# A change to a kernel

A Trainium2 kernel in raw Bass. Each change is traced through the code before it is run; then its result is given, and at the end why.

## The inputs

From the reference program:

~~~python
D_MODEL = 1024
BATCH = 1
SEQ = 1024
DEPTH = 2
DEC_BATCH = 8
DEC_SEQ = 4
PAST_LEN = 1024
PAGE_SIZE = 128
N_A = max(1, DEPTH // 2)
N_B = DEPTH - N_A
A_KDIM = 128
A_HEADS = D_MODEL // A_KDIM
A_VDIM = D_MODEL // A_HEADS
A_HK = A_HEADS * A_KDIM
A_HV = A_HEADS * A_VDIM
HGRN_CHUNK = 64
SB_HEAD_DIM = 64
SB_HEADS = D_MODEL // SB_HEAD_DIM
SB_HD = SB_HEADS * SB_HEAD_DIM
SB_BLOCK = 128
SB_BIAS_INIT = -6.0
D_FF = ((8 * D_MODEL // 3 + 255) // 256) * 256
PLE_DIM = 256
EPS = 1e-6
kernel_name = "yoco_hgrn2_stickbreaking_step"
_drawn_inputs = setup_inputs
def setup_inputs(seed: int = 0) -> dict:
    key = jax.random.key(seed)
    ks = jax.random.split(key, 32)
    n_pages = PAST_LEN // PAGE_SIZE
    n_used = DEC_BATCH * n_pages
    n_pool = n_used + n_used // 4
    f32 = jnp.float32
    def nrm(k, shape, scale=1.0):
        return jax.random.normal(k, shape, f32) * scale
    def gain(k, shape):
        return 1.0 + 0.02 * jax.random.normal(k, shape, f32)
    perm = jax.random.permutation(ks[0], n_pool).astype(jnp.int32)
    page_table = perm[:n_used].reshape(DEC_BATCH, n_pages)
    return {
        "x_prompt": nrm(ks[1], (BATCH, SEQ, D_MODEL)),
        "x_sample": nrm(ks[2], (DEC_BATCH, DEC_SEQ, D_MODEL)),
        "p_prompt": nrm(ks[3], (DEPTH, BATCH, SEQ, PLE_DIM)),
        "p_sample": nrm(ks[4], (DEPTH, DEC_BATCH, DEC_SEQ, PLE_DIM)),
        "state_hgrn": nrm(ks[5], (N_A, DEC_BATCH, A_HEADS, A_KDIM, A_VDIM), 0.3),
        "cache_k": nrm(ks[6], (n_pool, PAGE_SIZE, SB_HEADS, SB_HEAD_DIM)),
        "cache_v": nrm(ks[7], (n_pool, PAGE_SIZE, SB_HEADS, SB_HEAD_DIM)),
        "page_table": page_table,
        "a_lb": nrm(ks[8], (N_A + 1, A_HK), 0.1),
        "w_a_in": nrm(ks[9], (N_A, D_MODEL, 2 * A_HK + 2 * A_HV), D_MODEL ** -0.5),
        "g_a_onorm": gain(ks[10], (N_A, A_HV)),
        "w_a_o": nrm(ks[11], (N_A, A_HV, D_MODEL), A_HV ** -0.5),
        "g_kv": gain(ks[12], (D_MODEL,)),
        "w_kv": nrm(ks[13], (D_MODEL, 2 * SB_HD), D_MODEL ** -0.5),
        "w_b_q": nrm(ks[14], (N_B, D_MODEL, SB_HD), D_MODEL ** -0.5),
        "w_b_o": nrm(ks[15], (N_B, SB_HD, D_MODEL), SB_HD ** -0.5),
        "sb_bias": SB_BIAS_INIT + nrm(ks[24], (N_B, SB_HEADS), 0.1),
        "g_mix": gain(ks[16], (DEPTH, D_MODEL)),
        "g_ffn": gain(ks[17], (DEPTH, D_MODEL)),
        "w_ffn_in": nrm(ks[18], (DEPTH, D_MODEL, 2 * D_FF), D_MODEL ** -0.5),
        "w_ffn_out": nrm(ks[19], (DEPTH, D_FF, D_MODEL), D_FF ** -0.5),
        "g_ple": gain(ks[20], (DEPTH, D_MODEL)),
        "w_ple_in": nrm(ks[21], (DEPTH, PLE_DIM, D_MODEL), PLE_DIM ** -0.5),
        "w_ple_gate": nrm(ks[22], (DEPTH, D_MODEL, D_MODEL), D_MODEL ** -0.5),
        "g_final": gain(ks[23], (D_MODEL,)),
    }
def setup_inputs(seed=0):
    import zlib
    import numpy as np
    out = dict(_drawn_inputs(seed))
    spreads = {}
    factors = {'g_a_onorm': 5.338,
     'g_kv': 8.235,
     'sb_bias': 64.0,
     'g_mix': 2.714,
     'g_ffn': 3.393,
     'g_ple': 64.0,
     'g_final': 8.468,
     'w_b_q': 8.0,
     'w_b_o': 8.0}
    for name, (base, spread) in spreads.items():
        noise = np.random.default_rng([zlib.crc32(name.encode()), seed]).standard_normal(out[name].shape)
        drawn = base * np.exp(spread * noise) if base else spread * noise
        out[name] = __import__('jax').numpy.asarray(drawn.astype(out[name].dtype))
    for name, factor in factors.items():
        out[name] = (out[name] * factor).astype(out[name].dtype)
    return out
~~~

## The kernel

This version passes the check below. Parts that the changes do not touch are left out, as marked.

~~~python
from contextlib import ExitStack, contextmanager
import numpy as np
import concourse.bass as bass
from concourse import mybir
F32 = mybir.dt.float32
F32R = mybir.dt.float32r
BF16 = mybir.dt.bfloat16
I32 = mybir.dt.int32
ALU = mybir.AluOpType
ACT = mybir.ActivationFunctionType
AX_X = mybir.AxisListType.X
P = 128
D = 1024
KT = D // P
TP = 1024
NB, QS = 8, 4
TS = NB * QS
T = TP + TS
G = 3
GW = T // G
# ... lines 21 to 25 left out
HEADS_B = 16
PAIRS = HEADS_B // 2
HD = 64
NPG = 8
POOLPG = 80
EPS = 1e-6
SLAB = 8 * P
TILES_A = TP // P
# ... lines 34 to 36 left out
XQ, XK, XQD, XKD = NL, NL + 1, NL + 2, NL + 3
NX = NL + 4
GRP = 256
BIG = 1e30
KRING = 4
VRING = 4
N_A = HEADS_A * 6
N_F = FT * 3
N_P = KT * 2
N_KV = 16
N_Q = 8
N_O = 8
BEFORE = N_A + N_F + N_P + N_KV + N_Q
NSLAB = BEFORE + N_O + N_F + N_P
# ... lines 51 to 56 left out
class Count:
    def __init__(self):
        self.n = 0
        self.off = 0
    def up(self, k=1):
        self.n += k
        return self.n + self.off
    def at(self):
        return self.n + self.off
# ... lines 66 to 68 left out
        c.off = i * k
# ... lines 70 to 74 left out
        c.off = 0
def turns(eng, reps, peel, **counts):
    for t in range(peel):
        yield t
    with eng.Fori(peel, reps) as i, looped(i - peel, reps - peel, **counts):
        yield i
def wait(eng, sem, value):
    if isinstance(value, int) and value <= 0:
        return
    eng.wait_ge(sem, value)
def yoco_step(nc, wstream, xT, pT, state, kT_cache, v_cache, table, lbT, gains, g_on, sb_bias,
              yT, st_prompt, st_sample, kT_out, vT_out):
    with ExitStack() as ctx:
        def sb(name, shape, dt=F32):
            return ctx.enter_context(nc.sbuf_tensor(name, shape, dt))
        def sem(name):
            return ctx.enter_context(nc.semaphore(name))
        h_scratch = nc.dram_tensor("h_scratch", [P, KT, T], F32, kind="Internal").ap()
        qT_scratch = nc.dram_tensor("qT_scratch", [D, T], F32, kind="Internal").ap()
        psum = ctx.enter_context(nc.psum_tensor("psum", [P, 8, 512], F32))
        bank = [psum[:, i, :] for i in range(8)]
        h = sb("h", [P, KT, T])
        xh = sb("xh", [P, KT, T], F32R)
        xl = sb("xl", [P, KT, T], F32R)
        raw = sb("raw", [P, 2, SLAB])
        wh = sb("wh", [P, 2, SLAB], F32R)
        wl = sb("wl", [P, 2, SLAB], F32R)
        ah = sb("ah", [P, 2, T], F32R)
        al = sb("al", [P, 2, T], F32R)
        rstd = sb("rstd", [P, T])
        ident = sb("ident", [P, P])
        ones = sb("ones", [P, P])
        gain = sb("gain", [P, 8, KT])
        gon = sb("gon", [P, HEADS_A])
        lbr = sb("lbr", [P, 2, KT])
        lb = sb("lb", [P, KT])
        omlb = sb("omlb", [P, KT])
        biasB = sb("biasB", [P, HEADS_B])
# ... lines 113 to 119 stand in the diff
                self.at, self.place, self.size = 0, work if place is None else place, size
            def take(self, *shape):
                n = int(np.prod(shape))
                v = self.place[:, self.at:self.at + n]
                self.at += n
                assert self.at <= self.size, (self.at, self.size)
                if len(shape) == 2:
                    return v.rearrange("p (a b) -> p a b", a=shape[0])
                if len(shape) == 3:
                    return v.rearrange("p (a b c) -> p a b c", a=shape[0], b=shape[1])
                return v
# ... lines 131 to 134 left out
        split_go = sem("split_go")
        split_hi = sem("split_hi")
        w_ready = sem("w_ready")
        w_used = sem("w_used")
        unit_done = sem("unit_done")
# ... lines 140 to 174 left out
        a_ready = sem("a_ready")
        p_in = sem("p_in")
        stg_out = [sem("stg_out0"), sem("stg_out1")]
        y_done = sem("y_done")
# ... lines 179 to 198 stand in the diff
        tb_in = sem("tb_in")
        q_in = sem("q_in")
        pg_k = [sem(f"pg_k{i}") for i in range(KRING)]
        pg_v = [sem(f"pg_v{i}") for i in range(VRING)]
# ... lines 203 to 221 left out
        X = w.take(NX, GRP)
# ... lines 223 to 229 left out
        S = w.take(P)
        S0 = w.take(NB, P)
        dec = w.take(16)
        bmask = w.take(NB)
        maskA = sb("maskA", [P, NL + 1, P], BF16)
        reset = sb("reset", [P, T], BF16)
        w = Carve()
        sq = w.take(KT, GW)
        ssq = w.take(G, GW)
        gate_s = w.take(T)
        up_s = w.take(T)
# ... lines 241 to 253 stand in the diff
        bcol = w.take(PAIRS * 2 * QS)
        zer = w.take(P)
        suf = w.take(NPG, 64)
        szx = w.take(NPG + 1, 64)
        hw = Carve(h[:, :, :].rearrange("p k t -> p (k t)"), KT * T)
        kpg = hw.take(KRING, D)
        ssp = hw.take(NPG + 1, 64)
# ... lines 261 to 271 stand in the diff
        U_P0 = U_F0 + KT * 6
        U_KV = U_P0 + 16 * G
        U_Q = U_KV + KT * G
        U_O = U_Q + KT * G
# ... lines 276 to 278 left out
        def cols(g):
            return slice(g * GW, (g + 1) * GW)
        def flat(ap):
            return ap.bitcast(F32)
# ... lines 283 to 286 left out
        def _(sp):
            sp.dma_start(h[:, :, :], xT.rearrange("(k p) t -> p k t", p=P)).then_inc(s_xload, 16)
            n = Count()
            def load_slab(slot):
                i = n.up()
                wait(sp, w_ready, i - 2)
                src = wstream[bass.ds(i - 1, 1), :, :].rearrange("o p c -> (o p) c")
                sp.dma_start(raw[:, slot, :], src).then_inc(landed[slot], 16)
# ... lines 295 to 299 left out
            sp.wait_ge(rstd_done, 4 * G)
            sp.wait_ge(x_ready, 4 * G * KT)
            sp.wait_ge(xh_done, 4 * G * KT)
            sp.dma_start(h_scratch, h[:, :, :]).then_inc(h_away, 16)
            sp.dma_start(tbl[0:1, :], table).then_inc(tb_in, 16)
            sp.wait_ge(stg_out[0], 16 * 12)
            sp.wait_ge(stg_out[1], 16 * 12)
            for dst, src in ((qs_, qT_scratch), (kn[:, :, :], kT_out), (vnT, vT_out)):
                sp.dma_start(dst, src.rearrange("(j p) t -> p j t", p=P)[:, :, TP:T]).then_inc(q_in, 16)
            sp.wait_ge(h_away, 16)
            sp.wait_ge(tb_in, 16)
            def page(kind, m, p):
                ring, free, came, dst, src = ((KRING, kpg_free, pg_k, kpg, kT_cache) if kind == "k" else
                                              (VRING, vpg_free, pg_v, vpg, v_cache))
                phys = sp.value_load(tbl[0:1, bass.ds(m, 1)], min_val=0, max_val=POOLPG - 1)
# ... lines 315 to 344 stand in the diff
            sp.wait_ge(y_done, KT)
            sp.dma_start(yT.rearrange("(k p) t -> p k t", p=P), h[:, :, :]).then_inc(y_out, 16)
            sp.wait_ge(y_out, 16)
        @block.gpsimd
        def _(pool):
            own = Count()
            def did(ins):
                ins.then_inc(s_const, 1)
                pool.wait_ge(s_const, own.up())
            did(nc.gpsimd.memset(ident[:, :], 0.0))
            did(nc.gpsimd.affine_select(out=ident[:, :], in_=ident[:, :], compare_op=ALU.not_equal, fill=1.0,
                                        base=0, pattern=[[-1, P]], channel_multiplier=1))
# ... lines 357 to 383 left out
            def split(slot):
                i = n.up()
                arrived = ((n.n - 1) // 2 + 1) * 16 + n.off * 8
                pool.wait_ge(landed[slot], arrived)
                wait(pool, w_used, i - 1 if not isinstance(i, int) or i > 2 else 0)
                pool.sem_inc(split_go, 1)
                nc.gpsimd.tensor_copy(wh[:, slot, :], raw[:, slot, :]).then_inc(split_hi, 1)
                pool.wait_ge(split_hi, i)
                nc.gpsimd.tensor_tensor(wl[:, slot, :], raw[:, slot, :], flat(wh[:, slot, :]), ALU.subtract)\
                    .then_inc(w_ready, 1)
            split(0)
            split(1)
            pairs = BEFORE // 2 - 1
            with pool.Fori(0, pairs) as i, looped(i, pairs, n=(n, 2)):
                split(0)
# ... lines 399 to 405 stand in the diff
            for m, val, fill in ((mnew, 1.0, 0.0), (lnew, BIG, -BIG)):
                m3 = m.rearrange("p (b q) -> p b q", b=NB)
                did(nc.gpsimd.memset(m, val))
                did(nc.gpsimd.affine_select(out=m3, in_=m3, compare_op=ALU.is_ge, fill=fill, base=0,
                                            pattern=[[-QS, NB], [0, QS]], channel_multiplier=1))
                did(nc.gpsimd.affine_select(out=m3, in_=m3, compare_op=ALU.is_ge, fill=fill, base=-1,
                                            pattern=[[QS, NB], [1, QS]], channel_multiplier=-1))
            did(nc.gpsimd.memset(zer, 0.0))
# ... lines 414 to 419 stand in the diff
                split(1)
        @block.scalar
        def _(act):
            own, sqs, nsums = Count(), Count(), Count()
            units = Count()
            def did(ins):
                ins.then_inc(aself, 1)
                act.wait_ge(aself, own.up())
# ... lines 428 to 430 left out
            act.dma_start(biasB[:, :], sb_bias.broadcast_to([P, HEADS_B])).then_inc(s_cload, 16)
# ... lines 432 to 436 left out
            def norm(gi):
                for g in range(G):
# ... lines 439 to 442 left out
                    wait(act, ssq_done, i - 1)
# ... lines 444 to 452 left out
            forget, decays, exponents, kts, outs, osums, vts, states, heads, vtoks, ons = [Count() for _ in range(11)]
# ... lines 454 to 456 left out
            def tile_copies(rows, at, fresh):
                i = kts.up()
                act.wait_ge(pe_kt, i)
                wait(act, pe_u, i - 1)
                nc.scalar.activation(kdt[0:rows, :], bank[5][0:rows, 0:P], ACT.Copy).then_inc(kd_tok, 1)
                act.wait_ge(pe_o, outs.up())
                if fresh:
                    wait(act, on_done, ons.up() - 1)
                nc.scalar.activation(o_s[:, at:at + rows], bank[7][:, at:at + rows], ACT.Copy).then_inc(o_copied, 1)
# ... lines 466 to 479 left out
            def mix(head):
                wait(act, s_out, (heads.up() - 1) * 32)
                act.dma_start(S0, state[bass.ds(head, 1), :, :, :].rearrange("o p b v -> (o p) b v")).then_inc(s0_in, 16)
# ... lines 483 to 488 left out
                nc.scalar.activation(dec[:, TILES_A:16], ga[:, TP + QS - 1:T:QS], ACT.Exp).then_inc(e_done, 1)
# ... lines 490 to 501 left out
                act.dma_start(st_prompt[bass.ds(head, 1), :, :].rearrange("o p v -> (o p) v"), S).then_inc(s_out, 16)
# ... lines 503 to 507 left out
            for i in turns(
                    act, rounds, 1, own=(own, 5), fo=(forget, 1), de=(decays, 1), ex=(exponents, 5), kt=(kts, 9),
                    ou=(outs, 9), os=(osums, 5), vt=(vts, 9), st=(states, TILES_A + 2), he=(heads, 1), on=(ons, 5),
# ... lines 511 to 522 left out
            def ffn(gi):
                act.wait_ge(unit_free, units.at())
                norm(gi)
                with act.Fori(0, FT // 2) as i, looped(i, FT // 2, un=(units, 60), pr=(prods, 6)):
                    for buf in range(2):
                        gate_groups(ACT.Silu)
                        for g in range(G):
                            act.wait_ge(a_prod, prods.up())
                            nc.scalar.activation(ah[:, buf, cols(g)], up_s[:, cols(g)], ACT.Copy).then_inc(a_hi, 1)
                        units.up(G)
                    units.up(2 * KT * G)
            def ple(gi, layer):
                act.wait_ge(unit_free, units.at())
                act.dma_start(praw, pT[bass.ds(layer, 1), :, :, :].rearrange("o p k t -> (o p) k t")).then_inc(p_in, 16)
                norm(gi)
                act.wait_ge(p_in, 16 * ples.up())
                nc.scalar.activation(ah[:, :, :], praw, ACT.Copy).then_inc(a_hi, 1)
# ... lines 540 to 557 left out
            staged(qT_scratch)
            assert units.n == U_Q
            act.preload_act_table_set("natural_log_exp_and_others")
            mins, las, avs, seqs, ats = [Count() for _ in range(5)]
            act.wait_ge(maskd, 1)
            for half in range(2):
                act.wait_ge(pe_vn, half + 1)
                nc.scalar.activation(vn[0:TS, half * 512:(half + 1) * 512], bank[4 + half][0:TS, :], ACT.Copy)\
                    .then_inc(vn_done, 1)
            for j in turns(act, PAIRS, 1, own=(own, 16), mi=(mins, 16), la=(las, 16), av=(avs, 16), se=(seqs, 1),
# ... lines 568 to 575 stand in the diff
                        lb_ = wt[:, it % 3, 0:L]
                        act.wait_ge(min_done, mins.up())
                        did(nc.scalar.activation(lb_, lb_, ACT.Exp))
                        nc.scalar.activation(lb_, lb_, ACT.Ln, bias=c_one[:, 0:1]).then_inc(sp_in, 1)
                    if it == SX_STEP + 1:
                        act.wait_ge(sx_done, seq)
                        nc.scalar.activation(szl[:, 0:NPG, :], szl[:, 0:NPG, :], ACT.Exp)
                        nc.scalar.activation(szl[0:TS, NPG, :], szl[0:TS, NPG, :], ACT.Exp).then_inc(sl_exp, 1)
                        act.wait_ge(sl_exp, seq)
                        nc.scalar.activation(szl[:, 0:NPG, :], szl[:, 0:NPG, :], ACT.Ln, bias=c_one[:, 0:1])
                        nc.scalar.activation(szl[0:TS, NPG, :], szl[0:TS, NPG, :], ACT.Ln, bias=c_one[0:TS, 0:1])\
                            .then_inc(sl_done, 1)
                    if it == SA_STEP:
                        act.wait_ge(sla, seq)
                        nc.scalar.activation(szl[:, 0:NPG, :], szl[:, 0:NPG, :], ACT.Exp)
                        nc.scalar.activation(szl[0:TS, NPG, :], szl[0:TS, NPG, :], ACT.Exp).then_inc(sexp, 1)
                    if 1 <= it < 17:
                        n = it - 1
                        a = wt[:, n % 3, 0:P * (n // 2 + 1)]
                        act.wait_ge(la_done, las.up())
# ... lines 596 to 616 stand in the diff
            act.wait_ge(unit_free, units.at())
            assert units.n == U_P1
            norm(None)
            act.wait_ge(s_out, HEADS_A * 32)
# ... lines 621 to 623 left out
        def _(dve):
            own, units = Count(), Count()
            xhs, sqs, rst = Count(), Count(), Count()
            def did(ins):
                ins.then_inc(dself, 1)
                dve.wait_ge(dself, own.up())
            dve.wait_ge(s_cload, 64)
            did(nc.vector.tensor_tensor(lb[:, :], lbr[:, 0, :], lbr[:, 1, :], ALU.subtract))
            def evac(dst):
                for g in range(G):
                    dve.wait_ge(unit_done, units.up())
                    nc.vector.tensor_tensor(dst[:, cols(g)], bank[g][:, 0:GW], rstd[:, cols(g)], ALU.mult)\
                        .then_inc(unit_free, 1)
            def add_to_h(n):
                for g in range(G):
                    dve.wait_ge(unit_done, units.up())
                    nc.vector.tensor_tensor(h[:, n, cols(g)], h[:, n, cols(g)], bank[g][:, 0:GW], ALU.add)\
                        .then_inc(unit_free, 1)
            def norm(gi):
                wait(dve, unit_free, units.at())
# ... lines 644 to 654 left out
            ins_, exps, levs, us, os_, oc, orst_, heads, vts, gs, souts, fgs, ons = [Count() for _ in range(13)]
# ... lines 656 to 679 left out
            def operands(at, width, levels):
# ... lines 681 to 687 left out
                for slot, src in ((XQ, qa), (XK, ka), (XQD, qa), (XKD, ka)):
                    last = nc.vector.tensor_tensor(X[:, slot, 0:width], X[:, slot, 0:width], src[:, at:at + width],
                                                   ALU.mult)
                last.then_inc(xg_ready, 1)
            def scores(tile):
                for half, bk in ((0, 3), (1, 4)):
                    dve.wait_ge(pe_lev, levs.up())
                    nc.vector.tensor_tensor(prod[:, 3 * half:3 * half + 3, :],
                                            bank[bk][:, 0:3 * P].rearrange("p (l t) -> p l t", l=3),
                                            maskA[:, 3 * half:3 * half + 3, :], ALU.mult).then_inc(lev_free, 1)
# ... lines 698 to 784 left out
            for i in turns(
                    dve, rounds, 1, own=(own, 18), un=(units, 36), ins=(ins_, 4), ex=(exps, 6), le=(levs, 17), us=(us, 9),
# ... lines 787 to 792 left out
            def ffn(gi):
                norm(gi)
                with dve.Fori(0, FT // 2) as i, looped(i, FT // 2, un=(units, 60), ga=(gates, 6), hi=(his, 6)):
                    for buf in range(2):
# ... lines 797 to 803 left out
                        for g in range(G):
                            dve.wait_ge(a_hi, his.up())
                            nc.vector.tensor_tensor(al[:, buf, cols(g)], up_s[:, cols(g)], flat(ah[:, buf, cols(g)]),
                                                    ALU.subtract).then_inc(a_ready, 1)
# ... lines 808 to 810 left out
            def ple(gi):
                norm(gi)
                dve.wait_ge(a_hi, his.up())
                nc.vector.tensor_tensor(al[:, :, :], praw, flat(ah[:, :, :]), ALU.subtract).then_inc(a_ready, 1)
                with dve.Fori(0, KT) as n, looped(n, KT, un=(units, 6), ga=(gates, 3), own=(own, 3)):
                    evac(gate_s)
                    for g in range(G):
                        dve.wait_ge(gate_act, gates.up())
                        dve.wait_ge(unit_done, units.up())
# ... lines 820 to 823 left out
            def stage_tiles(scale):
                for i in turns(dve, KT // 2, 1, un=(units, 2 * G), ti=(tiles, 2)):
                    for s in range(2):
                        t = tiles.up()
                        for g in range(G):
                            dve.wait_ge(unit_done, units.up())
                            if g == 0:
                                wait(dve, stg_out[s], ((tiles.n - 1) // 2) * 16 + tiles.off * 8)
# ... lines 832 to 834 left out
            ple(G_PLE0)
            norm(G_KV)
            stage_tiles(1.0)
            stage_tiles(1.0)
# ... lines 839 to 845 stand in the diff
            for hh in range(2):
                r = slice(hh * HD, (hh + 1) * HD)
                nc.vector.tensor_copy(qblk[r, :, :, hh * QS:(hh + 1) * QS],
                                      qs_[r, :, :].rearrange("p j (b q) -> p j b q", b=NB))
            nc.vector.tensor_copy(bcol.rearrange("p (h q) -> p h q", q=QS),
                                  biasB[:, :].rearrange("p (h o) -> p h o", o=1).broadcast_to([P, HEADS_B, QS]))\
                .then_inc(qblk_done, 1)
            dve.wait_ge(qblk_done, 1)
            dve.wait_ge(pe_vn, 2)
            def scores_of(n):
# ... lines 856 to 864 stand in the diff
                            .broadcast_to([TS, HEADS_B, QS])
                        nc.vector.tensor_tensor(szl[:, 0:NPG, :], szx[:, 0:NPG, :],
                                                bank[7].rearrange("p (g c) -> p g c", g=NPG), ALU.subtract)
                        did(nc.vector.tensor_tensor(szl[new, NPG, :], szx[new, NPG, :], bank[3][new, 0:64],
                                                    ALU.subtract))
                        an = szl[new, NPG, :].rearrange("p (h q) -> p h q", q=QS)
                        nc.vector.tensor_tensor(an, an, lm, ALU.min).then_inc(sla, 1)
                    if it < 16:
                        i = zs.up()
                        dve.wait_ge(pe_z, i)
                        wait(dve, pe_at, i - 3)
# ... lines 876 to 878 left out
                    if 1 <= it < 17:
                        n = it - 1
                        L = P * (n // 2 + 1)
                        z, item = scores_of(n), wt[:, n % 3, 0:L]
                        bias = biasB[:, bass.ds(2 * j + n % 2, 1)]
                        dve.wait_ge(sp_in, sps.up())
                        did(nc.vector.scalar_tensor_tensor(item, z, bias, item, ALU.add, ALU.max))
                        did(nc.vector.tensor_tensor_scan(tb_[:, 0:L][:, ::-1], item[:, ::-1], item[:, ::-1], 0.0,
# ... lines 887 to 899 stand in the diff
                                                bcol.rearrange("p (o c) -> p o c", o=1).broadcast_to([P, NPG, 64]),
                                                ALU.add)
                        did(nc.vector.tensor_tensor(szx[new, NPG, :], bank[1][new, 0:64], bcol[new, :], ALU.add))
# ... lines 903 to 905 left out
                    if it == SX_STEP + 2:
                        dve.wait_ge(sl_done, seq)
# ... lines 908 to 914 left out
                        for pg in range(NPG - 2, -1, -1):
                            dve.wait_ge(suf_step, sufs.at())
                            nc.vector.tensor_tensor(suf[:, pg, :], suf[:, pg + 1, :], ssp[:, pg + 1, :], ALU.add)\
                                .then_inc(suf_step, 1)
                            sufs.up()
                    if it == STEPS - 1:
                        dve.wait_ge(sav, seq)
                        ov = bank[7][:, 0:64].rearrange("p (j e q) -> p j e q", e=2, q=QS)
                        for hh in range(2):
                            r = slice(hh * HD, (hh + 1) * HD)
                            did(nc.vector.tensor_copy(xh[r, :, bass.ds(j * QS + TP, QS)], ov[r, :, hh, :]))
                        for hh in range(2):
                            r = slice(hh * HD, (hh + 1) * HD)
# ... lines 928 to 938 stand in the diff
            ffn(G_FFN1)
            ple(G_PLE1)
            norm(None)
# ... lines 942 to 945 left out
        def _(pe):
            slabs, units, xs, norms = Count(), Count(), Count(), Count()
            mm = nc.tensor.matmul
            def slab():
                pe.wait_ge(w_ready, slabs.up())
# ... lines 951 to 953 left out
            def unit_start():
                wait(pe, unit_free, units.up() - G)
# ... lines 956 to 963 left out
            def product_x(n_tiles_k=KT):
                slot = slab()
                for g in range(G):
                    unit_start()
                    for k in range(KT):
                        last = exact(bank[g][:, 0:GW], slot, k, xh[:, k, cols(g)], xl[:, k, cols(g)], k == 0, k == KT - 1)
                    last.then_inc(unit_done, 1)
            def product_a(slot, tile, buf, first=True, last=True):
                for g in range(G):
                    unit_start()
                    exact(bank[g][:, 0:GW], slot, tile, ah[:, buf, cols(g)], al[:, buf, cols(g)], True, True)\
                        .then_inc(unit_done, 1)
            def norm(x=True):
                for g in range(G):
                    pe.wait_ge(ssq_done, norms.up())
                    mm(bank[4 + g][:, 0:GW], ones[:, :], ssq[:, g, :], start=True, stop=True).then_inc(nsum_done, 1)
# ... lines 980 to 983 left out
            groups, levs, kts, us, outs, heads, sds, ons, vts, atts, osqs, vtk = [Count() for _ in range(12)]
            osum = Count()
            def level_scores(c):
                ts = slice(c % 2 * P, c % 2 * P + P)
                for half, bk in ((0, 3), (1, 4)):
                    wait(pe, lev_free, levs.up() - 2)
                    for l in range(3 * half, 3 * half + 3):
                        lhs, rhs = (X[:, l, ts], X[:, l, ts]) if l < NL else (X[:, XK, ts], X[:, XQ, ts])
                        last = mm(bank[bk][:, (l % 3) * P:(l % 3 + 1) * P], lhs, rhs, start=True, stop=True)
                    last.then_inc(pe_lev, 1)
            def keys_transposed(c, rows):
                at = c % 2 * P
                i = kts.up()
                wait(pe, kd_tok, i - 1)
                nc.tensor.transpose(bank[5][0:rows, 0:P], X[:, XKD, at:at + rows], ident[:, :]).then_inc(pe_kt, 1)
            def tile_output(c):
# ... lines 1000 to 1002 left out
                mm(bank[6][:, 0:P], kdt[:, :], vtok[:, c, :], start=True, stop=True).then_inc(pe_u, 1)
                pe.wait_ge(att_done, atts.up())
                wait(pe, o_copied, outs.up() - 1)
                wait(pe, orstd_done, osqs.at())
                o = bank[7][:, at:at + P]
                mm(o, S, X[:, XQD, at:at + P], start=True, stop=False)
                mm(o, vtok[:, c, :], att[:, :], start=False, stop=True).then_inc(pe_o, 1)
            def output_sums(width):
                pe.wait_ge(osq_done, osqs.up())
                wait(pe, orstd_done, osqs.at() - 1)
                mm(bank[7][:, GRP:GRP + width], ones[:, :], prod.rearrange("p l t -> p (l t)")[:, 0:width],
                   start=True, stop=True).then_inc(pe_osum, 1)
            def v_transposed():
                pe.wait_ge(unit_free, units.at())
                for c in range(TILES_A + 1):
                    rows = P if c < TILES_A else TS
                    wait(pe, v_tok_done, vtk.up() - 2)
                    nc.tensor.transpose(bank[5 + c % 2][0:rows, 0:P], tv[:, c * P:c * P + rows], ident[:, :])\
                        .then_inc(pe_vt, 1)
            def mix(ahead):
# ... lines 1023 to 1046 left out
                pe.wait_ge(s0_in, heads.up() * 16)
# ... lines 1048 to 1050 left out
                for b in range(NB):
                    last = mm(o[:, QS * b:QS * b + QS], S0[:, b, :], X[:, XQD, QS * b:QS * b + QS], start=False,
                              stop=(b == NB - 1))
                last.then_inc(pe_o, 1)
                mm(bank[3][:, :], kdt[0:TS, :], vb[:, 0:4, :], start=True, stop=True)
                mm(bank[4][:, :], kdt[0:TS, :], vb[:, 4:8, :], start=True, stop=True).then_inc(pe_u, 1)
# ... lines 1057 to 1062 left out
                for half in range(2):
                    slot = slab()
# ... lines 1065 to 1070 left out
            for i in turns(
                    pe, rounds, 1, sl=(slabs, 6), un=(units, 36), gr=(groups, 5), le=(levs, 17), kt=(kts, 9), us=(us, 9),
                    ou=(outs, 9), he=(heads, 1), sd=(sds, 10), on=(ons, 5), vt=(vts, 9), at=(atts, 9), os=(osqs, 5),
# ... lines 1074 to 1077 left out
            def ffn():
                norm()
                with pe.Fori(0, FT // 2) as i, looped(i, FT // 2, sl=(slabs, 6), un=(units, 60), ar=(ars, 6)):
                    for _ in range(4):
                        product_x()
                    for buf in range(2):
                        slot = slab()
# ... lines 1085 to 1087 left out
            def ple():
                norm()
                pe.wait_ge(a_ready, ars.up())
                with pe.Fori(0, KT) as i, looped(i, KT, sl=(slabs, 2), un=(units, 6)):
                    product_x()
                    slot = slab()
                    for g in range(G):
                        unit_start()
                        for k in range(PK):
                            last = exact(bank[g][:, 0:GW], slot, k, ah[:, k, cols(g)], al[:, k, cols(g)], k == 0,
                                         k == PK - 1)
                        last.then_inc(unit_done, 1)
# ... lines 1100 to 1110 left out
            pairs, zs, ats, avs, vpgs = [Count() for _ in range(5)]
            tr = nc.tensor.transpose
            pe.wait_ge(unit_free, units.at())
            pe.wait_ge(q_in, 48)
            for j in range(PAIRS):
                last = tr(bank[4 + j // 4][0:TS, j % 4 * P:(j % 4 + 1) * P], vnT[:, j, :], ident[:, :])
                if j % 4 == 3:
                    last.then_inc(pe_vn, 1)
# ... lines 1119 to 1121 left out
            for b in turns(pe, PAIRS, 1, pa=(pairs, 1), zs=(zs, 16), at=(ats, 16), av=(avs, 16), vp=(vpgs, 8)):
                seq = pairs.up()
                def sample_scores(pages):
                    for pg in pages:
                        pe.wait_ge(pg_k[pg % KRING], (pg // KRING + 1) * 16 + b * (NPG // KRING * 16))
                        for jj in range(PAIRS):
                            at = pg * 64 + jj * 8
# ... lines 1129 to 1180 stand in the diff
                    if it in PAGE_STEPS:
                        if it == 0:
                            wait(pe, so_done, seq - 1)
                        sample_scores(PAGE_STEPS[it])
                    if it == SX_STEP - 1:
                        for jj in range(PAIRS):
                            last = mm(bank[1][0:TS, jj * 8:jj * 8 + 8], kn[:, jj, :],
                                      qblk[:, jj, bass.ds(b, 1), :].rearrange("p o c -> p (o c)"), start=True, stop=True)
                        last.then_inc(sz_done, 1)
# ... lines 1190 to 1198 left out
                    if SA_STEP < it <= SA_STEP + NPG:
                        pg = it - SA_STEP - 1
                        if pg == 0:
                            pe.wait_ge(sexp, seq)
                            mm(bank[7][:, 0:64], zer, szl[:, 0, :], start=True, stop=False)
                        pe.wait_ge(pg_v[pg % VRING], (pg // VRING + 1) * 16 + b * (NPG // VRING * 16))
                        for jj in range(PAIRS):
                            last = mm(bank[7][:, jj * 8:jj * 8 + 8], vslot(pg % VRING)[:, jj * P:(jj + 1) * P],
                                      szl[:, pg, jj * 8:jj * 8 + 8], start=False, stop=False)
                        last.then_inc(vpg_free, 1)
                        vpgs.up()
                        if pg == NPG - 1:
                            for jj in range(PAIRS):
# ... lines 1212 to 1222 stand in the diff
            ple()
            norm(False)
def kernel(x_prompt, x_sample, p_prompt, p_sample, state_hgrn, cache_k, cache_v, page_table, a_lb, w_a_in,
           g_a_onorm, w_a_o, g_kv, w_kv, w_b_q, w_b_o, sb_bias, g_mix, g_ffn, w_ffn_in, w_ffn_out, g_ple,
# ... lines 1227 to 1238 left out
    at = [0]
# ... lines 1240 to 1294 left out
    outs = {
# ... lines 1296 to 1316 left out
~~~

## The check

Each version is built for the chip and then run in the instruction-level simulator with its race detector on. The run must end, and the outputs must be finite and agree with the reference within bounds. A version can fail by a data race, a semaphore race, a deadlock, NaN or inf, wrong values, a read of memory that it has not written, or a refusal by the build. The simulator fills memory that was never written with NaN and refuses most reads of bytes that still belong to an earlier tile. The race detector takes semaphore waits and drains, with what follows from them, as order. Queue order serves between TensorE's matmuls and transposes, except in the row-tile case below; on another engine it does not order a compute instruction's write after an earlier compute instruction's read, whatever the distance. It also counts as data races, when nothing orders them, two engines on one PSUM bank and 32-partition quadrant, reads included; two matmuls from different row tiles of one tiling mode into one bank and quadrant; and two Pool instructions in which different Q7 cores both read or both write the same 16 partitions, the cores being counted from each operand's start partition. A wait on an engine's compute instruction covers its earlier compute instructions. Most reads of SBUF or PSUM bytes last written under another tensor's name are refused, padding included.

## Change 1, to the kernel above

~~~diff
--- before.py
+++ after.py
@@ -113,7 +113,7 @@
         c_eps = sb("c_eps", [P, 1])
         c_one = sb("c_one", [P, 1])
         c_epsv = sb("c_epsv", [P, 1])
-        WORK = 12900
+        WORK = 12880
         work = sb("work", [P, WORK])
         class Carve:
             def __init__(self, place=None, size=WORK):
@@ -179,20 +179,22 @@
         y_out = sem("y_out")
         h_away = sem("h_away")
         h_back = [sem(f"h_back{k}") for k in range(KT)]
-        pair_in = sem("pair_in")
+        kq_in = sem("kq_in")
+        kq_hi = sem("kq_hi")
+        kq_split = sem("kq_split")
+        v_in = sem("v_in")
         pe_v8 = sem("pe_v8")
-        v8_done = sem("v8_done")
+        v8_hi = sem("v8_hi")
+        v8_lo = sem("v8_lo")
         pe_z = sem("pe_z")
         min_done = sem("min_done")
         sp_in = sem("sp_in")
         la_done = sem("la_done")
         aexp = sem("aexp")
         pe_at = sem("pe_at")
-        at_act = sem("at_act")
-        at_dve = sem("at_dve")
+        at_hi = sem("at_hi")
+        at_lo = sem("at_lo")
         pe_av = sem("pe_av")
-        av_done = sem("av_done")
-        pe_ot = sem("pe_ot")
         o_hi = sem("o_hi")
         o_lo = sem("o_lo")
         maskd = sem("maskd")
@@ -241,13 +243,13 @@
         praw = w.take(PK, T)
         stage = w.take(2, T)
         w = Carve()
-        qc, kc, vc = w.take(TP), w.take(TP), w.take(TP)
-        v8 = w.take(KT, P)
+        vc = w.take(TP)
+        v8h, v8l = [sb(n, [P, KT, P], F32R)[:, :, :] for n in ("v8h", "v8l")]
         wt = w.take(3, TP)
         tb_ = w.take(TP)
-        aT = w.take(TP)
-        o_t = w.take(KT, P)
-        negm = w.take(P)
+        aTh, aTl = al[:, 0, 0:TP], al[:, 1, 0:TP]
+        negm = sb("negm", [P, P], BF16)
+        ident_b = sb("ident_b", [P, P], BF16)
         triP = w.take(P)
         mnew = w.take(TS)
         lnew = w.take(TS)
@@ -261,11 +263,14 @@
         szl = hw.take(NPG + 1, 64)
         vpg = hw.take(VRING - 1, D)
         vlast = w.take(D)
-        qblk = sb("qblk", [P, PAIRS, NB, 2 * QS])
-        vn = sb("vn", [TS, D])
+        qblk = w.take(PAIRS, NB, 2 * QS)
+        vn = w.take(D)
         qs_, _, vnT = [tb_[:, i * PAIRS * TS:(i + 1) * PAIRS * TS].rearrange("p (a b) -> p a b", a=PAIRS)
                          for i in range(3)]
-        kn = sb("kn", [P, PAIRS, TS])
+        kn = w.take(PAIRS, TS)
+        k_hi = [wh[:, e, :] for e in range(2)]
+        k_lo = [wl[:, e, :] for e in range(2)]
+        q_hl = [ah[:, e, 0:TP] for e in range(2)]
         tbl = sb("tbl", [1, NB * NPG], I32)
         U_A = HEADS_A * 36
         U_F0 = U_A + FT * 30
@@ -315,30 +320,44 @@
                 wait(sp, free, m - ring + 1)
                 sp.dma_start(vslot(p % ring) if kind == "v" else dst[:, p % ring, :],
                              src[bass.ds(phys, 1), :, :].rearrange("o p c -> (o p) c")).then_inc(came[p % ring], 16)
+            heads = Count()
+            def load_head(j, e):
+                wait(sp, kq_split, heads.up() - 1)
+                for slot, src in ((0, kT_out), (1, qT_scratch)):
+                    for half in range(2):
+                        sp.dma_start(raw[half * HD:(half + 1) * HD, slot, :], src[bass.ds(j * P + e * HD, HD), 0:TP])\
+                            .then_inc(kq_in, 16)
+            def load_v(j):
+                wait(sp, pe_v8, j)
+                sp.dma_start(vc, vT_out[bass.ds(j * P, P), 0:TP]).then_inc(v_in, 16)
+            sp.wait_ge(w_ready, BEFORE)
+            load_head(0, 0)
             for m in range(KRING):
                 page("k", m, m)
-            for j in turns(sp, PAIRS - 1, 1):
-                wait(sp, pe_z, j * 16)
-                for dst, src in ((qc, qT_scratch), (kc, kT_out), (vc, vT_out)):
-                    sp.dma_start(dst, src[bass.ds(j * P, P), 0:TP]).then_inc(pair_in, 16)
+            for j in turns(sp, PAIRS - 1, 1, he=(heads, 2)):
+                load_v(j)
+                load_head(j, 1)
                 for m in range(KRING, NPG):
                     page("k", j * NPG + m, m)
                 for m in range(NPG):
                     page("v", j * NPG + m, m)
+                load_head(j + 1, 0)
                 for m in range(NPG, NPG + KRING):
                     page("k", j * NPG + m, m)
             j = PAIRS - 1
-            sp.wait_ge(pe_z, j * 16)
-            for dst, src in ((qc, qT_scratch), (kc, kT_out), (vc, vT_out)):
-                sp.dma_start(dst, src[bass.ds(j * P, P), 0:TP]).then_inc(pair_in, 16)
+            load_v(j)
+            load_head(j, 1)
             for m in range(KRING, NPG):
                 page("k", j * NPG + m, m)
             for m in range(NPG):
                 page("v", j * NPG + m, m)
+            sp.wait_ge(kq_split, HEADS_B)
+            load_slab(0)
+            load_slab(1)
             sp.wait_ge(sav, NB)
             for k in range(KT):
                 sp.dma_start(h[:, k, :], h_scratch[:, k, :]).then_inc(h_back[k], 16)
-            rest = (NSLAB - BEFORE) // 2
+            rest = (NSLAB - BEFORE) // 2 - 1
             with sp.Fori(0, rest) as i, looped(i, rest, n=(n, 2)):
                 load_slab(0)
                 load_slab(1)
@@ -399,7 +418,8 @@
                 split(1)
             pool.wait_ge(stg_out[0], 16 * 12)
             pool.wait_ge(stg_out[1], 16 * 12)
-            for m, val, fill, base in ((negm, 0.0, -BIG, -1), (triP, 1.0, 0.0, 0)):
+            did(nc.gpsimd.tensor_copy(ident_b[:, :], ident[:, :]))
+            for m, val, fill, base in ((negm[:, :], 0.0, -BIG, -1), (triP, 1.0, 0.0, 0)):
                 did(nc.gpsimd.memset(m, val))
                 did(nc.gpsimd.affine_select(out=m, in_=m, compare_op=ALU.is_ge, fill=fill, base=base,
                                             pattern=[[-1, P]], channel_multiplier=1))
@@ -414,6 +434,26 @@
             did(nc.gpsimd.memset(suf[:, NPG - 1, :], 0.0))
             did(nc.gpsimd.memset(qblk[:, :, :, :], 0.0))
             pool.sem_inc(maskd, 1)
+            pool.wait_ge(unit_done, U_Q)
+            heads = Count()
+            def split_head(j, e):
+                i = heads.up()
+                pool.wait_ge(kq_in, 64 * i)
+                if not isinstance(j, int) or j > 0:
+                    pool.wait_ge(pe_z, j * 16 - 1 + e)
+                pool.sem_inc(split_go, 1)
+                nc.gpsimd.tensor_copy(q_hl[e], raw[:, 1, :])
+                nc.gpsimd.tensor_copy(k_hi[e], raw[:, 0, :]).then_inc(kq_hi, 1)
+                pool.wait_ge(kq_hi, 2 * i - 1)
+                low = slice(HD, P)
+                nc.gpsimd.tensor_tensor(q_hl[e][low, :], raw[low, 1, :], flat(q_hl[e][low, :]), ALU.subtract)\
+                    .then_inc(kq_hi, 1)
+                pool.wait_ge(kq_hi, 2 * i)
+                nc.gpsimd.tensor_tensor(k_lo[e], raw[:, 0, :], flat(k_hi[e]), ALU.subtract).then_inc(kq_split, 1)
+            for j in turns(pool, PAIRS, 1, he=(heads, 2)):
+                split_head(j, 0)
+                split_head(j, 1)
+            pool.wait_ge(pe_z, 16 * PAIRS)
             rest = (NSLAB - BEFORE) // 2
             with pool.Fori(0, rest) as i, looped(i, rest, n=(n, 2)):
                 split(0)
@@ -568,8 +608,8 @@
                            at=(ats, 16)):
                 seq = seqs.up()
                 act.wait_ge(pe_v8, seq)
-                nc.scalar.activation(v8, psum[:, 4:6, :].rearrange("p a (b c) -> p (a b) c", c=P), ACT.Copy)\
-                    .then_inc(v8_done, 1)
+                nc.scalar.activation(v8h, psum[:, 4:6, :].rearrange("p a (b c) -> p (a b) c", c=P), ACT.Copy)\
+                    .then_inc(v8_hi, 1)
                 for it in range(STEPS):
                     if it < 16:
                         L = P * (it // 2 + 1)
@@ -596,21 +636,19 @@
                         nc.scalar.activation(a, a, ACT.Exp).then_inc(aexp, 1)
                     if 2 <= it < 18:
                         n = it - 2
-                        L = min(P * (n // 2 + 1), 512)
+                        L = P * (n // 2 + 1)
                         i = ats.up()
                         act.wait_ge(pe_at, i)
                         wait(act, pe_av, i - 1)
-                        nc.scalar.activation(aT[:, 0:L], bank[4][:, 0:L], ACT.Copy).then_inc(at_act, 1)
+                        nc.scalar.activation(aTh[:, 0:L], psum[:, 4:6, :].rearrange("p a b -> p (a b)")[:, 0:L],
+                                             ACT.Copy).then_inc(at_hi, 1)
                     if 3 <= it < 19:
                         n = it - 3
+                        r = slice(n % 2 * HD, (n % 2 + 1) * HD)
                         act.wait_ge(pe_av, avs.up())
-                        if n == 0:
-                            wait(act, pe_ot, seq - 1)
-                        nc.scalar.activation(o_t[:, n // 2, n % 2 * HD:(n % 2 + 1) * HD], bank[6][:, 0:HD], ACT.Copy)\
-                            .then_inc(av_done, 1)
-                act.wait_ge(pe_ot, seq)
-                nc.scalar.activation(xh[:, bass.ds(j, 1), 0:TP].rearrange("p o t -> p (o t)"),
-                                     psum[:, 4:6, :].rearrange("p a b -> p (a b)"), ACT.Copy).then_inc(o_hi, 1)
+                        nc.scalar.activation(xh[r, bass.ds(j, 1), n // 2 * P:(n // 2 + 1) * P],
+                                             bank[6][r, 0:P].rearrange("p (o t) -> p o t", o=1), ACT.Copy)\
+                            .then_inc(o_hi, 1)
             units.up(KT * G)
             ffn(G_FFN1)
             ple(G_PLE1, 1)
@@ -839,7 +877,7 @@
             norm(G_MIX1)
             stage_tiles(HD ** -0.5)
             assert units.n == U_Q
-            zs, sps, seqs, sufs, ats, hard = [Count() for _ in range(6)]
+            zs, sps, seqs, sufs, ats, outs = [Count() for _ in range(6)]
             new = slice(0, TS)
             dve.wait_ge(maskd, 1)
             dve.wait_ge(q_in, 48)
@@ -856,9 +894,19 @@
                 L = P * (n // 2 + 1)
                 return psum[:, 2 * (n % 2):2 * (n % 2) + 2, :].rearrange("p a b -> p (a b)")[:, 0:L]
             for j in turns(dve, PAIRS, 1, own=(own, 32 + SOWN), zs=(zs, 16), sp=(sps, 16), se=(seqs, 1),
-                           su=(sufs, NPG), at=(ats, 8)):
+                           su=(sufs, NPG), at=(ats, 16), ou=(outs, 16)):
                 seq = seqs.up()
+                dve.wait_ge(v8_hi, seq)
+                nc.vector.tensor_tensor(v8l, psum[:, 4:6, :].rearrange("p a (b c) -> p (a b) c", c=P), flat(v8h),
+                                        ALU.subtract).then_inc(v8_lo, 1)
                 for it in range(STEPS):
+                    if 4 <= it < 20:
+                        n = it - 4
+                        r = slice(n % 2 * HD, (n % 2 + 1) * HD)
+                        dve.wait_ge(o_hi, outs.up())
+                        at = (r, bass.ds(j, 1), slice(n // 2 * P, (n // 2 + 1) * P))
+                        nc.vector.tensor_tensor(xl[at], bank[6][r, 0:P].rearrange("p (o t) -> p o t", o=1),
+                                                flat(xh[at]), ALU.subtract).then_inc(o_lo, 1)
                     if it == SL_STEP:
                         dve.wait_ge(stail, seq)
                         lm = lnew[new, bass.ds(j * QS, QS)].rearrange("p (o q) -> p o q", o=1)\
@@ -887,13 +935,12 @@
                                                          ALU.add, ALU.bypass))
                         nc.vector.scalar_tensor_tensor(item, z, bias, tb_[:, 0:L], ALU.add, ALU.subtract)\
                             .then_inc(la_done, 1)
-                    if 10 <= it < 18:
+                    if 2 <= it < 18:
                         n = it - 2
                         L = P * (n // 2 + 1)
-                        i = ats.up()
-                        dve.wait_ge(pe_at, zs.n - 16 + zs.off + n + 1 if it >= 16 else zs.at() - 2)
-                        dve.wait_ge(pe_av, zs.n - 16 + zs.off + n if it >= 16 else zs.at() - 3)
-                        nc.vector.tensor_copy(aT[:, 512:L], bank[5][:, 0:L - 512]).then_inc(at_dve, 1)
+                        dve.wait_ge(at_hi, ats.up())
+                        nc.vector.tensor_tensor(aTl[:, 0:L], psum[:, 4:6, :].rearrange("p a b -> p (a b)")[:, 0:L],
+                                                flat(aTh[:, 0:L]), ALU.subtract).then_inc(at_lo, 1)
                     if it == SX_STEP:
                         dve.wait_ge(sz_done, seq)
                         nc.vector.tensor_tensor(szx[:, 0:NPG, :], bank[7].rearrange("p (g c) -> p g c", g=NPG),
@@ -928,11 +975,6 @@
                             last = nc.vector.tensor_tensor(xl[r, :, bass.ds(j * QS + TP, QS)], ov[r, :, hh, :],
                                                            flat(xh[r, :, bass.ds(j * QS + TP, QS)]), ALU.subtract)
                         last.then_inc(so_done, 1)
-                dve.wait_ge(o_hi, seq)
-                nc.vector.tensor_tensor(xl[:, bass.ds(j, 1), 0:TP].rearrange("p o t -> p (o t)"),
-                                        psum[:, 4:6, :].rearrange("p a b -> p (a b)"),
-                                        flat(xh[:, bass.ds(j, 1), 0:TP].rearrange("p o t -> p (o t)")),
-                                        ALU.subtract).then_inc(o_lo, 1)
             for n in range(KT):
                 dve.wait_ge(h_back[n], 16)
                 add_to_h(n)
@@ -1129,52 +1171,49 @@
                             last = mm(bank[7][:, at:at + 8], kpg[:, pg % KRING, jj * P:(jj + 1) * P],
                                       qblk[:, jj, bass.ds(b, 1), :].rearrange("p o c -> p (o c)"), start=True, stop=True)
                         last.then_inc(kpg_free, 1)
-                pe.wait_ge(pair_in, seq * 48)
-                wait(pe, o_lo, seq - 1)
+                pe.wait_ge(v_in, seq * 16)
                 for c in range(KT):
                     last = tr(bank[4 + c // 4][:, c % 4 * P:(c % 4 + 1) * P], vc[:, c * P:(c + 1) * P], ident[:, :])
                 last.then_inc(pe_v8, 1)
                 for it in range(STEPS):
                     if it < 16:
                         qt, hh = it // 2, it % 2
-                        L = P * (qt + 1)
-                        r = slice(hh * HD, (hh + 1) * HD)
+                        before = P * qt
+                        qq = q_hl[hh][:, before:before + P]
+                        if it < 2:
+                            pe.wait_ge(kq_split, 2 * b + it + 1)
                         wait(pe, la_done, zs.up() - 2)
                         if it == SL_STEP:
                             pe.wait_ge(sla, seq)
-                        for half in range(-(-(L - P) // 512)):
-                            n = min(512, L - P - 512 * half)
-                            mm(bank[2 * hh + half][:, 0:n], qc[r, qt * P:(qt + 1) * P],
-                               kc[r, 512 * half:512 * half + n], start=True, stop=True)
-                        at = (L - P) % 512
-                        own = bank[2 * hh + (L - P) // 512][:, at:at + P]
-                        mm(own, qc[r, qt * P:(qt + 1) * P], kc[r, L - P:L], start=True, stop=False)
-                        mm(own, ident[:, :], negm, start=False, stop=True).then_inc(pe_z, 1)
+                        def score(out, keys, last):
+                            mm(out, qq, k_hi[hh][:, keys], start=True, stop=False)
+                            mm(out, qq, k_lo[hh][:, keys], start=False, stop=last)
+                        for half in range(-(-before // 512)):
+                            n = min(512, before - 512 * half)
+                            score(bank[2 * hh + half][:, 0:n], slice(512 * half, 512 * half + n), True)
+                        out = bank[2 * hh + before // 512][:, before % 512:before % 512 + P]
+                        score(out, slice(before, before + P), False)
+                        mm(out, ident_b[:, :], negm[:, :], start=False, stop=True).then_inc(pe_z, 1)
                     if 3 <= it < 19:
                         n = it - 3
-                        qt, hh = n // 2, n % 2
-                        if n == 0:
-                            pe.wait_ge(v8_done, seq)
                         i = avs.up()
-                        pe.wait_ge(at_act, i)
-                        if n >= 8:
-                            pe.wait_ge(at_dve, n - 7 + (b * 8))
-                        wait(pe, av_done, i - 1)
-                        for c in range(qt + 1):
-                            last = mm(bank[6][:, 0:HD], aT[:, c * P:(c + 1) * P],
-                                      v8[:, c, hh * HD:(hh + 1) * HD], start=(c == 0), stop=(c == qt))
+                        pe.wait_ge(at_lo, i)
+                        wait(pe, o_lo, i - 1)
+                        out = bank[6][:, 0:P]
+                        for c in range(n // 2 + 1):
+                            keys = slice(c * P, (c + 1) * P)
+                            mm(out, v8h[:, c, :], aTh[:, keys], start=(c == 0), stop=False)
+                            mm(out, v8h[:, c, :], aTl[:, keys], start=False, stop=False)
+                            last = mm(out, v8l[:, c, :], aTh[:, keys], start=False, stop=(c == n // 2))
                         last.then_inc(pe_av, 1)
                     if 2 <= it < 18:
                         n = it - 2
-                        qt, hh = n // 2, n % 2
                         i = ats.up()
                         pe.wait_ge(aexp, i)
                         if n == 0:
-                            pe.wait_ge(v8_done, seq)
-                        wait(pe, at_act, i - 1)
-                        if n >= 9:
-                            pe.wait_ge(at_dve, n - 8 + (b * 8))
-                        for c in range(qt + 1):
+                            pe.wait_ge(v8_lo, seq)
+                        wait(pe, at_lo, i - 1)
+                        for c in range(n // 2 + 1):
                             last = tr(bank[4 + c // 4][:, c % 4 * P:(c % 4 + 1) * P],
                                       wt[:, n % 3, c * P:(c + 1) * P], ident[:, :])
                         last.then_inc(pe_at, 1)
@@ -1212,11 +1251,7 @@
                                 last = mm(bank[7][:, jj * 8:jj * 8 + 8], vn[0:TS, jj * P:(jj + 1) * P],
                                           szl[0:TS, NPG, jj * 8:jj * 8 + 8], start=False, stop=(jj == PAIRS - 1))
                             last.then_inc(sav, 1)
-                pe.wait_ge(av_done, avs.at())
-                for c in range(KT):
-                    last = tr(bank[4 + c // 4][:, c % 4 * P:(c % 4 + 1) * P], o_t[:, c, :], ident[:, :])
-                last.then_inc(pe_ot, 1)
-            pe.wait_ge(o_lo, PAIRS)
+            pe.wait_ge(o_lo, 16 * PAIRS)
             pe.wait_ge(so_done, NB)
             products(N_O)
             ffn()
~~~

### Trace

1. Hunks in order.
   - `WORK` goes from 12900 to 12880.
   - Semaphores are replaced: `kq_in`, `kq_hi`, `kq_split`, `v_in`, `v8_hi`, `v8_lo`, `at_hi` and `at_lo` are new.
   - Layout: `v8h`, `v8l`, `negm` and `ident_b` become tensors; `aTh`/`aTl` lie in `al`; `qblk`, `vn` and `kn` move into `work`; `k_hi`/`k_lo`/`q_hl` lie in `wh`/`wl`/`ah`.
   - SP: `load_head`, `load_v`, and two slabs loaded early.
   - Pool: `ident_b` and `split_head`.
   - ACT: `v8h`, `aTh`, and direct `xh` writes.
   - DVE: `v8l`, `aTl`, and per-step `xl` writes.
   - PE: scores on banks 0-3, transposes on 4-5, products on 6; the final transposes go.

2. Space in bytes per partition.
   - `h`, `xh`, `xl`: 3 x 33792 = 101376.
   - `raw`, `wh`, `wl`: 24576, giving 125952.
   - `ah`, `al`: 16896, giving 142848.
   - `rstd` 4224, `ident` and `ones` 1024, small tensors 480 and 12: 148588.
   - `work` 51520: 200108. `maskA` 1536 and `reset` 2112: 203756.
   - `v8h`, `v8l` 8192: 211948. `negm`, `ident_b` 512 and `tbl` 256: 212716.
   
   The Trainium skill's SBUF page gives about 208 KiB usable, taken here as about 212,800. The printed tensors leave about 100 bytes; padding or an unprinted tensor could use them. The printed sum fits, narrowly.

3. The attention carve: `vc` 1024, `wt` to 4096, `tb_` to 5120, masks to 5312, `bcol` 5376, `zer` 5504, `suf` 6016, `szx` 6592, `vlast` 7616, `qblk` 8128, `vn` 9152, `kn` 9408. It fits 12880. The FFN carve ends at 2816 + 3 x 1056 + 2 x 2112 = 10208 if `PK` is 2 (`PLE_DIM` 256). The mixer carve has lines left out, so whether it fits 12880 cannot be formed.

4. Do the moved tensors overwrite live bytes? `qblk` spans 7616-8128, `vn` 8128-9152 and `kn` 9152-9408, over `praw` and `stage` (8096-10208). The `kn` DMA follows SP's `stg_out` waits, the `qblk` memset follows Pool's, and ACT writes `vn` after `act.wait_ge(maskd, 1)`, which Pool raises after them. The earlier `praw` reads precede the staging that those waits cover. All bytes keep the name `work`. `vn[0:TS]` rows are written before being read.

5. Raw reuse. `sp.wait_ge(w_ready, BEFORE)` covers every earlier slab read. Head 1 waits for nothing more, head 2 for `kq_split` 1, head 16 for 15. Four DMAs give 64 per head, and only one head is in flight, so `kq_in >= 64*i` has one meaning. `load_v(j)` waits `pe_v8 >= j`, so `v_in` likewise has one load in flight and `vc` is free.

6. Pool's `split_head`. `unit_done >= U_Q` covers PE's reads of `wh`, `wl` and `ah`. Head (1,0) waits `pe_z` 15, the increment at step 14, the last even head; head (1,1) waits 16; head (7,1) waits 112. Each matches the last reader of that buffer.

7. Can Pool's upper-half subtraction meet the preceding copies on different cores? It starts at partition 64, where the check counts core 0, while the full copy used core 4. The `k_hi` copy carries `kq_hi`, its wait covers the earlier `q_hl` copy, and `pool.wait_ge(kq_hi, 2 * i)` holds `k_lo` after the half operation. The GPSIMD page requires such a wait where an instruction reads what a different core wrote, as the half operation does after the `q_hl` copy, and it is there.

8. Score values. Lower partitions of `q_hl` hold rounded q, upper ones the remainder; both halves of `raw` slot 0 hold k. A 128-row contraction with `k_hi` gives (qh+ql)kh, and the second with `k_lo` gives (qh+ql)kl. At step 8, `before` is 512: bank 0 is filled and the diagonal opens bank 1 at column 0. At step 2, `before` is 128: the diagonal's start clears bits in bank 0 but leaves the finished columns' data, as the PSUM page states. The mask product adds `negm` last. `ident_b` and `negm` are complete before `kq_split`, which PE waits for as `2*b+it+1`: 1 and 2, then 15 and 16 for b = 7.

9. V products. `v8h` is [keys, chunk, 128 dims]; `aTh` is [keys, queries]. Bank 6 becomes [128 dims, 128 queries], and rows `r` carry the wanted head, matching `xh[r, j, tile]`. The three products omit only low times low. ACT and DVE inputs from PSUM number one each, with fp32r outputs in SBUF.

10. Banks 4, 5 and 6.
   - ACT writes `v8h`, DVE follows `v8_hi`, and PE's first transpose follows `v8_lo`.
   - Transpose n waits `at_lo` n-1; DVE reads banks 4-5 only after `at_hi`.
   - The product for n waits `at_lo` n and `o_lo` n-1; DVE reads bank 6 only after ACT's `o_hi`.
   - The next pair's `vc` transposes follow PE's wait for the sixteenth `at_lo`.
   - ACT overwrites `aTh` after `pe_av` n-1, which follows DVE's read of it; `aTl` inherits that through `at_hi`. Overwriting `v8h` follows `pe_v8`, behind the previous products on PE, which the TensorE page completes in program order.

11. Is there a wait cycle? At step 4, DVE first waits `o_hi` 1, produced by ACT step 3 after PE's product 0, which needed `at_lo` 1 from DVE step 2. PE step 4 then uses `o_lo` 1 and `at_lo` 2, from DVE steps 4 and 3. ACT step 4 waits `pe_at` for n = 2, which PE reaches afterwards. In step 18 the order is the same. SP's `load_head(j+1, 0)` needs head (j,1), whose `pe_z` condition belongs to the preceding pair; all value pages of pair j are issued before it. No cycle appears.

12. The last products. DVE handles n = 15 at step 19, and PE later waits `o_lo >= 128`. `STEPS` is left out; the printed old code proves only 19 steps, so 20 is an open condition. The ACT and DVE `own` totals are unaffected, since the removed operations used no `did`. After all pairs, Pool waits `pe_z` 128 before overwriting `wh`; SP loads two slabs after `kq_split` 16, and the loop shrinks by one, so the slab total stays.

13. Forecast. The riskiest new access is Pool's rewrite of `wh`, `wl` and `ah` under PE's scores, closed by `pe_z, j * 16 - 1 + e`. The core overlap is closed by `kq_hi`. What stays open is space of about 100 printed bytes, the hidden mixer carve, and the hidden `STEPS`. No printed line forces a failure, so a pass is expected.

Verdict before the run: it passes the check (chance of passing: 76 in 100).

### Result

The version passed the check.

## Why change 1 passed

A near version failed with a data race:

~~~text
RaceCondition: Serialization hazard (Pool instruction with Q7 core 0 reading SBUF partitions 64-79 then Pool instruction with Q7 core 4 reading SBUF partitions 64-79): the earlier instruction is Pool instruction #360 and engine Pool is only synchronized with Pool instructions through #359 when the current instruction issues; two Q7 cores both reading, or both writing, the same 16 SBUF partitions at the same time can corrupt data and hang the Pool engine (seen on trn2 hardware). Make the Pool engine wait for the earlier instruction's completion before it issues the current one.
Earlier instruction:
[cut]
~~~

From that version to this one:

~~~diff
--- before.py
+++ after.py
@@ -445,7 +445,9 @@
                 nc.gpsimd.tensor_copy(q_hl[e], raw[:, 1, :])
                 nc.gpsimd.tensor_copy(k_hi[e], raw[:, 0, :]).then_inc(kq_hi, 1)
-                pool.wait_ge(kq_hi, i)
+                pool.wait_ge(kq_hi, 2 * i - 1)
                 low = slice(HD, P)
-                nc.gpsimd.tensor_tensor(q_hl[e][low, :], raw[low, 1, :], flat(q_hl[e][low, :]), ALU.subtract)
+                nc.gpsimd.tensor_tensor(q_hl[e][low, :], raw[low, 1, :], flat(q_hl[e][low, :]), ALU.subtract)\
+                    .then_inc(kq_hi, 1)
+                pool.wait_ge(kq_hi, 2 * i)
                 nc.gpsimd.tensor_tensor(k_lo[e], raw[:, 0, :], flat(k_hi[e]), ALU.subtract).then_inc(kq_split, 1)
             for j in turns(pool, PAIRS, 1, he=(heads, 2)):
@@ -1199,5 +1201,5 @@
                         wait(pe, o_lo, i - 1)
                         out = bank[6][:, 0:P]
-                        for c in range(qt + 1):
+                        for c in range(n // 2 + 1):
                             keys = slice(c * P, (c + 1) * P)
                             mm(out, v8h[:, c, :], aTh[:, keys], start=(c == 0), stop=False)
~~~

The easiest place to break is `split_head` on Pool. The half subtraction `raw[low, 1, :], flat(q_hl[e][low, :])` starts at partition 64, so its core 0 reads partitions 64-79. The next operation, into `k_lo[e]`, starts at partition 0, so there core 4 reads those partitions. The check counts this as a data race, and the message states the same rule.

In the near version `kq_hi` rose once per head, on the `k_hi` copy, and `pool.wait_ge(kq_hi, i)` waited for that copy, which covers the `q_hl` copy before it but not the half subtraction after it. No wait followed the half subtraction before `k_lo`. The message names #360, core 0, then core 4 on 64-79, with Pool synchronized only through #359. Likely #359 is the `k_hi` copy, #360 the half subtraction and the current instruction the `k_lo` subtraction.

In this version the half subtraction also carries `.then_inc(kq_hi, 1)`. The waits become `2 * i - 1`, which covers both copies, and `pool.wait_ge(kq_hi, 2 * i)`, which holds `k_lo`: 1 and 2 for head 1, 31 and 32 for head 16. The diff's other hunk, on PE, mends a separate fault that the message does not concern: in the near version `qt` came from the score block as `it // 2`, so `range(qt + 1)` took too many chunks, for instance 2 in place of 1 at step 3. Between heads, `kq_in` at `64 * i` depends on `load_head`, which waits for the previous `kq_split`, so `k_lo` has finished before the next copies.

The trace in hindsight. Step 7 decided it: it placed the half operation on core 0 against core 4, and closed both neighbours with `kq_hi`. The byte total of 212716, with about 100 left under about 212,800, recounts.

Three doubts rested on left-out lines, and the result settles them for this build and simulator. The space fits, the mixer carve fits 12880, and `STEPS` is at least 20, since `pe.wait_ge(o_lo, 16 * PAIRS)` needs the DVE work at step 19. Step 10 did not treat the hand-over of banks 4 and 5 from the `vn` copies to the first `vc` transposes, whose deciding lines are left out; the run raised no race there. Behaviour on the chip is not run.

To carry over. When a Pool sequence mixes operands starting at partition 0 and at partition 64, check for a completion wait or an explicit drain between each two instructions in which different Q7 cores both read or both write the same 16 partitions, and recount the semaphore values when a second increment per round is added.
